# Two-layer conditioned trunk with attention, state-space mixing, MLPs and final RMS norm

A Trainium2 kernel in Tile, and a series of changes to it. Each change is traced through the code, then its result is given.

The kernel keeps 256 tokens of width 2048 in SBUF as two `x` tiles and adds to them a mixer and a squared-ReLU MLP for each of two layers, scaled and gated by vectors computed from the conditioning input. Most weights are streamed by SP into SBUF, split by ScalarE and VectorE into `hi` and `lo` parts, and multiplied on TensorE as three products that are summed in PSUM. The eight PSUM banks are shared as five `accp` and three `misc` slots of one bank each. After the last MLP, `Ending` scales each token by its inverse root mean square and by the row `frow`, and SP stores the result. Engine order comes from the tracked tile accesses and slot releases, with a few explicit issue-order edges in `up_wide`.

## The inputs

The reference program's inputs, by name, type and shape:

~~~text
x: float32 [1, 256, 2048]
c: float32 [1, 2048]
ada_w: float32 [2, 2048, 12288]
ada_b: float32 [2, 12288]
norm_mix: float32 [2, 2048]
norm_ffn: float32 [2, 2048]
ffn_w1: float32 [2, 2048, 8192]
ffn_w2: float32 [2, 8192, 2048]
even_w_in: float32 [1, 2048, 5120]
pool_w: float32 [1, 4, 128, 128]
pool_scale: float32 [1, 512]
even_w_out: float32 [1, 1024, 2048]
ssm_w_in: float32 [1, 2048, 10304]
ssm_conv_w: float32 [1, 4, 6144]
ssm_conv_b: float32 [1, 6144]
ssm_dt_bias: float32 [1, 64]
ssm_a_log: float32 [1, 64]
ssm_d: float32 [1, 64]
ssm_norm: float32 [1, 4096]
ssm_w_out: float32 [1, 4096, 2048]
final_norm: float32 [2048]
~~~

## The kernel

This version passes the check below. Parts that the changes do not touch are left out, as marked.

~~~python
from contextlib import ExitStack, nullcontext
import concourse.bass as bass
import concourse.tile as tile
from concourse import mybir
from concourse.masks import make_identity
from concourse._compat import with_exitstack
F32 = mybir.dt.float32
F32R = mybir.dt.float32r
AF = mybir.ActivationFunctionType
ALU = mybir.AluOpType
PSUM = bass.MemoryType.PSUM
DRAM = bass.MemoryType.DRAM
P = 128
T = 256
D = 2048
KT = D // P
EPS = 1e-6
GROUPS = 8
WINDOWS = (2, 4, 8, 16)
ALIGN, ROOM = 256, 16
MOVING, PAIR, THREE = (0, 0), (16, 0), (16, 16)
C_NMIX, C_NFFN, C_FIN, C_ADAB = 0, 32, 64, 80
C_PSCALE = C_ADAB + 192
C_CW = C_PSCALE + 4
C_CB = C_CW + 192
C_SNORM = C_CB + 48
C_DTB = C_SNORM + 32
C_ALOG = C_DTB + 1
C_SKIP = C_ALOG + 64
C_ALL = C_SKIP + 64
@with_exitstack
def trunk(ctx, tc, xin, cb, fin, adaT, par, m0, m1, tri_in, icnt, pw_in,
          wvq, wq2, wu, wqk, wo, sdt, sx, sz_in, swo, w1, w1w, w2, out):
    nc = tc.nc
    V, S, G, PE, SP = nc.vector, nc.scalar, nc.gpsimd, nc.tensor, nc.sync
    const = ctx.enter_context(tc.tile_pool(name="const", bufs=1))
    wp = ctx.enter_context(tc.tile_pool(name="weights", bufs=4))
    tp = ctx.enter_context(tc.tile_pool(name="temps", bufs=2))
    sp = ctx.enter_context(tc.tile_pool(name="small", bufs=4))
    accp = ctx.enter_context(tc.tile_pool(name="accp", bufs=5, space=PSUM))
    misc = ctx.enter_context(tc.tile_pool(name="miscp", bufs=3, space=PSUM))
    dram = ctx.enter_context(tc.tile_pool(name="scratch", bufs=1, space=DRAM))
    ones = const.tile([P, P], F32, name="ones")
    V.memset(ones, 1.0)
    x = [const.tile([P, D], F32, name=f"x{c}") for c in range(2)]
    cond = const.tile([P, D], F32, name="cond", tag="cond")
# ... lines 47 to 50 left out
    prm = const.tile([P, C_ALL], F32, name="prm")
# ... lines 52 to 54 left out
    tri = const.tile([P, P], F32, name="tri")
    SP.dma_start(tri, tri_in)
    ident = const.tile([P, P], F32, name="ident")
    make_identity(nc, ident)
    mhalf = const.tile([P, 2], F32, name="mhalf")
    V.memset(mhalf, -0.5)
    def xb(b, c):
        return x[c][:, b * 512:(b + 1) * 512]
    def pcol(c, n=1):
        return prm[:, c:c + n]
    SH1, SC1, G1, SH2, SC2, G2 = range(6)
    acc_ada = [const.tile([P, 96], F32, name=f"ada{l}") for l in range(2)]
    mod = [[const.tile([P, KT], F32, name=f"mod{l}_{i}") for i in range(6)] for l in range(2)]
    def ada_tile(l, i, kt):
        raw = wp.tile([P, D], F32, name="raw")
        SP.dma_start(raw, adaT[l, i * KT + kt])
        V.scalar_tensor_tensor(raw, raw, 1.0, cond, op0=ALU.mult, op1=ALU.mult,
                               accum_out=acc_ada[l][:, i * KT + kt:i * KT + kt + 1])
    def ada_finish(l, i, k0, n):
        src = acc_ada[l][:, i * KT + k0:i * KT + k0 + n]
        bias = pcol(C_ADAB + l * 96 + i * KT + k0, n)
        dst = mod[l][i][:, k0:k0 + n]
        if i in (SC1, SC2):
            tmp = sp.tile([P, 4], F32, name="adatmp")
            V.scalar_tensor_tensor(tmp[:, 0:n], src, 1.0, bias, op0=ALU.add, op1=ALU.add)
            V.tensor_tensor(dst, tmp[:, 0:n], pcol((C_NMIX if i == SC1 else C_NFFN) + l * KT + k0, n), op=ALU.mult)
        else:
            V.tensor_tensor(dst, src, bias, op=ALU.add)
    def ada_jobs(l, kinds, n=4):
        jobs = []
        for k0 in range(0, KT, n):
            for kt in range(k0, k0 + n):
                for i in kinds:
                    jobs.append((l, i, kt, n if kt == k0 + n - 1 else 0))
        return jobs
    def ada_run(job):
        l, i, kt, n = job
        ada_tile(l, i, kt)
        if n:
            ada_finish(l, i, kt + 1 - n, n)
            if i in (G1, G2) and kt == KT - 1:
                gate_row(l, i)
    gate, rows = [None], {}
    def gate_row(l, i):
        ps = misc.tile([P, 512], F32, name="mp")
        PE.transpose(ps[0:KT, 0:P], mod[l][i], ident)
        row = tp.tile([P, P], F32, name="grow", tag="corr", bufs=1)
        S.activation(row[0:KT], ps[0:KT, 0:P], AF.Copy)
        dr = dram.tile([KT, P], F32, name=f"g_dr{l}{i}")
        S.dma_start(dr, row[0:KT])
        rows[l, i] = dr
    def load_gate(l, i, tile):
        gate[0] = tile
        SP.dma_start(tile, rows[l, i].partition_broadcast(P))
    def gb(b, g=None):
        g = gate[0][:, b * 4:(b + 1) * 4, :] if g is None else g
        return g.rearrange("p k f -> p (k f)")
    class Feed:
        def __init__(self, jobs, slots, wait=0):
            self.jobs, self.rate = list(jobs), len(jobs) / slots
            self.credit = -wait * self.rate
        def tick(self):
            self.credit += self.rate
            while self.jobs and self.credit >= 1.0 - 1e-9:
                self.credit -= 1.0
                ada_run(self.jobs.pop(0))
        def drain(self, cond=lambda job: True):
            while self.jobs and cond(self.jobs[0]):
                ada_run(self.jobs.pop(0))
    feed = [Feed([], 1)]
    def load(ap, nk, width, off=MOVING):
        raw = wp.tile([P, D], F32, name="raw")
        SP.dma_start(raw[:, 0:nk * width], ap)
        half = nk // 2
        parts = [split(wp, raw[:, s * half * width:(s + 1) * half * width], half, off) for s in range(2)]
        feed[0].tick()
        return parts
    def split(pool, src, rows, off=MOVING):
        n = src.shape[1]
        hi, lo = (pool.tile([P, D // 2 + ROOM], F32R, name=name, align_bytes=ALIGN)[:, o:o + n] for name, o in zip(("hi", "lo"), off))
        S.activation(hi, src, AF.Copy)
        V.tensor_tensor(lo, src, hi.bitcast(F32), op=ALU.subtract)
        return hi.rearrange("p (k w) -> p k w", k=rows), lo.rearrange("p (k w) -> p k w", k=rows), rows
    class Stream:
        def __init__(self, aps, width):
            self.aps, self.width, self.halves, self.raw = aps, width, [], None
        def half(self, i):
            while len(self.halves) <= i:
                n = len(self.halves)
                ap, nk = self.aps[n // 2]
                if n % 2 == 0:
                    self.raw = wp.tile([P, D], F32, name="raw")
                    SP.dma_start(self.raw[:, 0:nk * self.width], ap)
                size = nk // 2 * self.width
                self.halves.append(split(wp, self.raw[:, (n % 2) * size:(n % 2 + 1) * size], nk // 2, PAIR))
                if n % 2:
                    feed[0].tick()
            return self.halves[i]
    def load_row(ap, pool):
        raw = pool.tile([P, D // 2], F32, name="rawh")
        SP.dma_start(raw, ap)
        return split(wp, raw, 1, THREE)
    def mm(acc, hi, lo, r, first, last, one=False, skip=False):
        if one:
            PE.matmul(acc, hi, r[:, 0:T], start=first, stop=False, skip_group_check=skip)
            PE.matmul(acc, hi, r[:, T:2 * T], start=False, stop=False, skip_group_check=skip)
            PE.matmul(acc, lo, r[:, 0:T], start=False, stop=last, skip_group_check=skip)
        else:
            PE.matmul(acc, hi, r, start=first, stop=False)
            PE.matmul(acc[:, T:2 * T], lo, r[:, 0:T], start=False, stop=last)
    def mm_chunk(acc, hi, lo, r, c, first):
        def part(ap):
            return ap.rearrange("p (s c t) -> p s c t", s=2, c=2)[:, :, c, :]
        PE.matmul(part(acc), hi, part(r), start=first and c == 0, stop=False, skip_group_check=True)
        PE.matmul(acc[:, T + c * P:T + (c + 1) * P], lo, r[:, c * P:(c + 1) * P], start=False, stop=False, skip_group_check=True)
    def opening(h, stream, nt, extra=None):
        acc = [accp.tile([P, 512], F32, name="acc") for _ in range(nt)]
        def tiles(kt):
            hi, lo, n = stream.half(kt // 2)
            for t in range(nt):
                ts = slice(t * P, (t + 1) * P)
                yield acc[t], hi[:, kt % 2, ts], lo[:, kt % 2, ts], h(kt)
# ... lines 177 to 185 left out
        for kt in range(8):
            if kt == 1:
                h.piece_of(1, 1)
            if kt in (2, 4, 6):
                stream.half(3 + kt // 2)
            if kt in (2, 6):
                h.piece(2 + kt // 4)
            for a, hi, lo, r in tiles(kt):
                mm_chunk(a, hi, lo, r, 1, False)
            if extra:
                extra(kt)
        for kt in range(8, KT):
            for a, hi, lo, r in tiles(kt):
                PE.matmul(a, hi, r, start=False, stop=False, skip_group_check=True)
                PE.matmul(a[:, T:2 * T], lo, r[:, 0:T], start=False, stop=(kt == KT - 1), skip_group_check=True)
            if extra:
                extra(kt)
        return acc
    def gemm_ws(aps, rhs, width):
        nt = width // P
        acc = [accp.tile([P, 512], F32, name="acc") for _ in range(nt)]
        kt = 0
        total = sum(n for _, n in aps)
        for ap, nk in aps:
            for hi, lo, n in load(ap, nk, width, PAIR):
                for t, j in [(t, j) for t in range(nt) for j in range(n)]:
                    k = kt + j
                    ts = slice(t * P, (t + 1) * P)
                    mm(acc[t], hi[:, j, ts], lo[:, j, ts], rhs(k), k == 0, k == total - 1)
                kt += n
        return acc
    def xs_step(acc, a, hi, lo, first, last, cs=(0, 1)):
        for c in cs:
            ah, al = a[:, c * P:(c + 1) * P], a[:, T + c * P:T + (c + 1) * P]
            PE.matmul(acc[c], ah, hi, start=first, stop=False)
            PE.matmul(acc[c], ah, lo, start=False, stop=False)
            PE.matmul(acc[c], al, hi, start=False, stop=last)
    def gemm_xs(aps, lhs, width, done=None, nx=None):
        acc = [accp.tile([P, 512], F32, name="acc") for _ in range(2)]
        kt = 0
        total = sum(n for _, n in aps)
        for ap, nk in aps[:len(aps) - 2] if done else aps:
            for hi, lo, n in load(ap, nk, width):
                for j in range(n):
                    xs_step(acc, lhs(kt), hi[:, j, :], lo[:, j, :], kt == 0, kt == total - 1)
                    kt += 1
        if done:
            tail = [part for ap, nk in aps[len(aps) - 2:] for part in load(ap, nk, width)]
            for c in range(2):
                for k in range(8):
                    if c:
                        nx.beside(k)
                    hi, lo, n = tail[k // 2]
                    xs_step(acc, lhs(kt + k), hi[:, k % 2, :], lo[:, k % 2, :], kt + k == 0, k == 7, (c,))
                done(acc[c], c)
        return acc
    def chunks(ap, n=4):
        return [(ap[c], n) for c in range(ap.shape[0])]
    def evac(ps, dst):
        S.activation(dst, ps[:, 0:T], AF.Copy)
        V.tensor_tensor(dst, ps[:, T:2 * T], dst, op=ALU.add)
    ssq = [None, None]
    def add_square(b, c):
        if ssq[0] is None:
            ssq[0] = sp.tile([P, 8], F32, name="ssq")
        sq = tp.tile([P, 512], F32, name="sq", tag="gt", bufs=3)
        S.activation(sq, xb(b, c), AF.Square, accum_out=ssq[0][:, b * 2 + c:b * 2 + c + 1])
    def rms_base(n=3):
        t = sp.tile([P, 2], F32, name="sst")
        V.tensor_tensor(t, ssq[0][:, 0:2], ssq[0][:, 2:4], op=ALU.add)
        if n == 3:
            V.tensor_tensor(t, t, ssq[0][:, 4:6], op=ALU.add)
        ssq[1] = sp.tile([P, 2], F32, name="ssb")
        V.tensor_scalar(ssq[1], t, 1.0 / D, EPS, op0=ALU.mult, op1=ALU.add)
    def rms(c, n=3):
        ms = sp.tile([P, 1], F32, name="ms")
        base = ssq[1][:, c:c + 1]
        if n == 2:
            V.scalar_tensor_tensor(ms, ssq[0][:, 4 + c:5 + c], 1.0 / D, base, op0=ALU.mult, op1=ALU.add)
            base = ms
        V.scalar_tensor_tensor(ms, ssq[0][:, 6 + c:7 + c], 1.0 / D, base, op0=ALU.mult, op1=ALU.add)
        if c:
            ssq[0] = None
        r = sp.tile([P, 1], F32, name="rc")
        G.tensor_tensor(r, ms, mhalf[:, 0:1], op=ALU.pow)
        return r
    class Hidden:
        def __init__(self, l, a, b, stream=None, pool=None, base=3):
            self.l, self.a, self.b, self.stream, self.base = l, a, b, stream, base
            self.r, self.h, self.ready = [None, None], [None] * 4, None
            self.xr = pool.tile([P, KT, T], F32, name="xr", bufs=1) if pool else None
        def start(self, c):
            self.r[c] = rms(c, self.base)
        def beside(self, k):
            if self.xr is not None:
                if k == 7:
                    self.turn_out(0, 0)
            elif k in (2, 4):
                self.stream.half(k // 2 - 1)
            elif k == 7:
                self.piece_of(0, 0)
                self.ready = self.scaled(1, 0, True)
        def tile(self, i):
            if self.h[i] is None:
                self.h[i] = const.tile([P, 4, 2 * T], F32R, name=f"h{i}", tag=f"h{i}", align_bytes=ALIGN)
            return self.h[i]
        def scaled(self, i, c, on_act):
            xr = tp.tile([P, 512], F32, name="xr", tag="gt", bufs=3)
            if on_act:
                S.activation(xr, xb(i, c), AF.Copy, scale=self.r[c])
            else:
                V.tensor_scalar(xr, xb(i, c), self.r[c], None, op0=ALU.mult)
            return xr
        def turned(self, i):
            xr = [self.scaled(i, c, c == 1) for c in range(2)]
            out = []
            for j in range(2):
                ps = misc.tile([P, 512], F32, name="mp")
                for k in range(2):
                    for c in range(2):
                        PE.transpose(ps[:, k * T + c * P:k * T + (c + 1) * P],
                                     xr[c][:, (j * 2 + k) * P:(j * 2 + k + 1) * P], ident)
                out.append(ps)
            return out
        def turned_of(self, i, c, on_act=True):
            xr, self.ready = self.ready or self.scaled(i, c, on_act), None
            ps = misc.tile([P, 512], F32, name="mp")
            for k in range(4):
                PE.transpose(ps[:, k * P:(k + 1) * P], xr[:, k * P:(k + 1) * P], ident)
            return ps
        def turn_out(self, i, c):
            ps = self.turned_of(i, c, i % 2 == 0)
            dst = self.xr[:, i * 4:(i + 1) * 4, c * P:(c + 1) * P]
            src = ps.rearrange("p (k t) -> p k t", k=4)
            if i % 2:
                S.activation(dst, src, AF.Copy)
            else:
                self.turned_last = V.tensor_copy(dst, src)
        def affine(self, kt):
            return mod[self.l][self.a][:, kt:kt + 1], mod[self.l][self.b][:, kt:kt + 1]
        def make(self, kt, t, hf=None):
            hf = hf or tp.tile([P, T], F32, name="hf", tag="hf")
            hv = self(kt)
            sc, bi = self.affine(kt)
            S.activation(hv[:, 0:T], t, AF.Identity, bias=bi, scale=sc)
            S.activation(hf, t, AF.Identity, bias=bi, scale=sc)
            V.tensor_tensor(hv[:, T:2 * T], hf, hv[:, 0:T].bitcast(F32), op=ALU.subtract)
            return hf
        def piece(self, i):
            for j, ps in enumerate(self.turned(i)):
                for k in range(2):
                    kt = i * 4 + j * 2 + k
                    self.modulate(kt, ps[:, k * T:(k + 1) * T], 0, T)
        def piece_of(self, i, c):
            ps = self.turned_of(i, c)
            for k in range(4):
                self.modulate(i * 4 + k, ps[:, k * P:(k + 1) * P], c * P, P)
        def modulate(self, kt, src, t0, n):
            hf = tp.tile([P, T], F32, name="hf", tag="hf")[:, 0:n]
            hv = self(kt)
            sc, bi = self.affine(kt)
            hi, lo = hv[:, t0:t0 + n], hv[:, T + t0:T + t0 + n]
            V.tensor_scalar(hf, src, sc, bi, op0=ALU.mult, op1=ALU.add)
            S.activation(hi, hf, AF.Copy)
            V.tensor_tensor(lo, hf, hi.bitcast(F32), op=ALU.subtract)
        def __call__(self, kt):
            return self.tile(kt // 4)[:, kt % 4, :]
    def gated(ps, b, c, g=None):
        t = tp.tile([P, 512], F32, name="gt", tag="gt", bufs=3)
        V.tensor_tensor(t, ps, gb(b, g), op=ALU.mult)
        return V.tensor_tensor(xb(b, c), xb(b, c), t, op=ALU.add)
    class Ending:
        def load(self):
            self.frow = const.tile([P, D], F32, name="cond", tag="cond")
            SP.dma_start(self.frow, fin.partition_broadcast(P))
        def weigh(self, b, c):
            V.tensor_tensor(xb(b, c), xb(b, c), self.frow[:, b * 512:(b + 1) * 512], op=ALU.mult)
        def beside(self, k):
            pass
        def start(self, c):
            r = rms(c)
            for b in (3, 0, 1, 2):
                o = self.out[c][:, b * 512:(b + 1) * 512]
                if b == 3:
                    V.scalar_tensor_tensor(o, xb(b, c), r, self.frow[:, b * 512:(b + 1) * 512], op0=ALU.mult, op1=ALU.mult)
                elif b == 2:
                    V.tensor_scalar(o, xb(b, c), r, None, op0=ALU.mult)
                else:
                    S.activation(o, xb(b, c), AF.Copy, scale=r)
                SP.dma_start(out[c, :, b * 512:(b + 1) * 512], o)
    def up_wide(h, jobs):
# ... lines 377 to 380 left out
        with tc.tile_pool(name="sweep1", bufs=4) as fp:
            acc = [accp.tile([P, 512], F32, name="acc") for _ in range(5)] + [misc.tile([P, 512], F32, name="mp") for _ in range(3)]
            for kt in range(KT):
                for half in range(2):
                    last = h.last_gate if 0 < 2 * kt + half < 4 else h.turned_last
                    if half == 0:
                        h.make(kt, h.xr[:, kt, :])
                    elif jobs:
                        with tc.issue_after(h.turned_last.ins):
                            ada_run(jobs.pop(0))
                    with tc.issue_after(last.ins) if kt + half else nullcontext():
                        hi, lo, _ = load_row(w1w[kt, :, half * 1024:(half + 1) * 1024], fp)
                    for j in range(8):
                        n = half * 8 + j
                        ts = slice(j * P, (j + 1) * P)
                        mm(acc[n // 2][:, (n % 2) * T:(n % 2 + 1) * T], hi[:, 0, ts], lo[:, 0, ts], h(kt),
                           kt == 0 and n % 2 == 0, kt == KT - 1, True, True)
        return acc
    def mlp(l, h, nx, wide=()):
        wacc = up_wide(h, list(wide)) if wide else None
        if wide:
            h.pools.close()
        with tc.tile_pool(name=f"mlp{l}", bufs=2) as mp:
            ym = [mp.tile([P, D], F32, name=f"ym{c}", bufs=1) for c in range(2)]
            hid = {}
            def new_hid(q, b):
                hid[q, b] = mp.tile([P, 4, 2 * T], F32R, name="hid", bufs=5, align_bytes=ALIGN)
                return hid[q, b]
            def new_z():
                return mp.tile([P, T], F32, name="z", bufs=3)
            def squared_relu(src, z, ht, t):
                hi, lo = ht[:, t, 0:T], ht[:, t, T:2 * T]
                S.activation(z, src, AF.Relu)
                S.activation(hi, z, AF.Square)
                S.activation(z, z, AF.Square)
                V.tensor_tensor(lo, z, hi.bitcast(F32), op=ALU.subtract)
            def up(q, b, first=False):
                acc = opening(h, h.stream, 4) if first else gemm_ws(chunks(w1[l, q * 4 + b]), h, 512)
                ht = new_hid(q, b)
                for t in range(4):
                    z = new_z()
                    evac(acc[t], z)
                    squared_relu(z, z, ht, t)
            def down(q, b):
                def done(acc, c):
                    gated(acc, b, c)
                    add_square(b, c)
                    if b == 3:
                        nx.start(c)
                    elif isinstance(nx, Ending):
                        nx.weigh(b, c)
                aps, lhs = chunks(w2[l, q, b]), lambda k: hid[q, k // 4][:, k % 4, :]
                if q == 3 and b == 3:
                    feed[0].drain()
                    rms_base()
                    gemm_xs(aps, lhs, 512, done, nx)
                    return
                acc = gemm_xs(aps, lhs, 512)
                for c in range(2):
                    yv = ym[c][:, b * 512:(b + 1) * 512]
                    if q == 0:
                        S.activation(yv, acc[c], AF.Copy)
                    elif q < 3:
                        V.tensor_tensor(yv, acc[c], yv, op=ALU.add)
                        if q == 2:
                            V.tensor_tensor(yv, yv, gb(b), op=ALU.mult)
                            V.tensor_tensor(xb(b, c), xb(b, c), yv, op=ALU.add)
                    else:
                        done(acc[c], c)
            if wide:
                for b in range(4):
# ... lines 452 to 454 left out
                up(1, 0)
            else:
                for b in range(4):
                    up(0, b, first=(b == 0))
            for q in range(4):
                if q == 3 and isinstance(nx, Ending):
                    nx.load()
                    nx.out = ym
                if q == 1:
                    feed[0].drain(lambda job: job[0] == l)
                    load_gate(l, G2, mp.tile([P, KT, P], F32, name="gate", bufs=1))
# ... lines 466 to 471 left out
    def mixer0(ctx0, jobs2, following):
        maskp = ctx0.enter_context(tc.tile_pool(name="maskp", bufs=1, side="right"))
        mask0 = maskp.tile([P, 384], F32, name="mask0")
        mask1 = maskp.tile([P, 768], F32, name="mask1")
        inv = maskp.tile([P, 4, 16], F32, name="inv")
        pw = maskp.tile([P, 4, P], F32, name="pw")
        vt = [[maskp.tile([P, 512], F32, name=f"v{g}{c}") for c in range(2)] for g in range(3)]
        with tc.tile_pool(name="sweep0", bufs=4) as fp:
# ... lines 480 to 485 left out
            vacc = [[(accp.tile([P, 512], F32, name="acc") if g * 2 + c < 5 else misc.tile([P, 512], F32, name="mp"))
                     for c in range(2)] for g in range(3)]
            qacc = [misc.tile([P, 512], F32, name="mp") for _ in range(2)]
            jobs = ada_jobs(0, (SC1, SH1), 1)
            full = {}
            part = [tp.tile([P, 512], F32, name="part", tag="gt", bufs=3) for _ in range(2)]
            def half_row(kt, half):
                raw = fp.tile([P, D // 2], F32, name="rawh")
# ... lines 494 to 517 left out
            def quarter(acc, t):
                return acc[t // 2][:, (t % 2) * T:(t % 2 + 1) * T]
            def key_rows(step):
                if step % 2 == 0:
                    full["keys"] = load(wqk[0, step // 2], 4, 512, THREE)
                hi, lo, _ = full["keys"][step % 2]
                for j in range(2):
                    k = step * 2 + j
                    for t in range(4):
                        ts = slice(t * P, (t + 1) * P)
                        mm(quarter(kacc, t), hi[:, j, ts], lo[:, j, ts], h(k), k == 0 and t % 2 == 0, k == KT - 1, True, True)
            def values_out(g):
                for c in range(2):
                    S.activation(vt[g][c], vacc[g][c], AF.Copy)
            for kt in range(KT):
# ... lines 533 to 535 left out
                if kt == KT // 2:
                    for t in range(4):
                        S.activation(quarter(part, t), quarter(qacc, t), AF.Copy)
                    kacc = [misc.tile([P, 512], F32, name="mp") for _ in range(2)]
# ... lines 540 to 548 left out
        with tc.tile_pool(name="mix0", bufs=2) as mp:
# ... lines 550 to 553 left out
            catp = ctx0.enter_context(tc.tile_pool(name="catp", bufs=1, side="right"))
            cat_a = catp.tile([P, 4, 2 * T], F32R, name="cat_a", align_bytes=ALIGN)
            cat_p = catp.tile([P, 4, 2 * T], F32R, name="cat_p", align_bytes=ALIGN)
            wins = [mp.tile([P, 16 + T], F32, name=f"win{i}", bufs=1) for i in range(4)]
            for w in wins:
                G.memset(w[:, 0:16], 0.0)
            def head(pr, par, qk):
                hd = 2 * pr + par
                sl = slice(par * 64, par * 64 + 64)
                s0 = mp.tile([P, 384], F32, name="s0")
                s1 = mp.tile([P, 768], F32, name="s1")
                mx = mp.tile([P, 4], F32, name="mx")
                nb = mp.tile([P, 2], F32, name="nb")
                den = mp.tile([P, 2], F32, name="den")
                rden = mp.tile([P, 2], F32, name="rden")
                ps = misc.tile([P, 512], F32, name="mp")
# ... lines 570 to 572 left out
                ps = misc.tile([P, 512], F32, name="mp")
# ... lines 574 to 576 left out
                ps = misc.tile([P, 512], F32, name="mp")
# ... lines 578 to 586 left out
                pt = mp.tile([P, 9 * P], F32, name="pt")
# ... lines 588 to 593 left out
                for i0, i1 in ((0, 4), (4, 8), (8, 9)):
                    ps = misc.tile([P, 512], F32, name="mp")
# ... lines 596 to 599 left out
                o = misc.tile([P, 512], F32, name="mp")
# ... lines 601 to 607 left out
            def new_qk():
                return mp.tile([P, T], F32, name="qk", bufs=9)
# ... lines 610 to 630 left out
            for gi in range(4):
# ... lines 632 to 634 left out
                for j in range(gi + 1):
                    n = wins[2 + j % 2]
                    V.tensor_tensor(n[:, 16:], s[:, 16:], s[:, 16 - (1 << j):16 + T - (1 << j)], op=ALU.add)
                    s = n
                d = mp.tile([P, T], F32, name="dif", bufs=1)
                V.scalar_tensor_tensor(d, s[:, 16:], 1.0 / WINDOWS[gi], u[:, 16:], op0=ALU.mult, op1=ALU.subtract)
                f = mp.tile([P, 16], F32, name="fix")
                V.tensor_tensor(f, s[:, 16:32], inv[:, gi, :], op=ALU.mult)
                V.tensor_tensor(d[:, 0:16], f, u[:, 16:32], op=ALU.subtract)
                ps = misc.tile([P, 512], F32, name="mp")
                PE.matmul(ps[:, 0:T], pw[:, gi, :], d, start=True, stop=True)
                scol = pcol(C_PSCALE + gi)
                S.activation(cat_p[:, gi, 0:T], ps[:, 0:T], AF.Copy, scale=scol)
                V.scalar_tensor_tensor(cat_p[:, gi, T:2 * T], ps[:, 0:T], scol, cat_p[:, gi, 0:T].bitcast(F32),
                                       op0=ALU.mult, op1=ALU.subtract)
        nx = following()
        for b0 in (0, 2):
            acc = [[accp.tile([P, 512], F32, name="acc") for _ in range(2)] for _ in range(2)]
            if b0 == 0:
                load_gate(0, G1, const.tile([P, KT, P], F32, name="gate", tag="h3", align_bytes=ALIGN))
            for i, cat in enumerate((cat_a, cat_p)):
                parts = []
                for b in (b0, b0 + 1):
                    parts.append(load(wo[b, i], 4, 512))
                if i and b0:
                    feed[0].drain()
                    rms_base(2)
                for cs in ((0,), (1,)) if i and b0 else ((0, 1),):
                    for b in (b0, b0 + 1):
                        for k in range(4):
                            if cs == (1,):
                                nx.beside((b - b0) * 4 + k)
                            hi, lo, n = parts[b - b0][k // 2]
                            xs_step(acc[b - b0], cat[:, k, :], hi[:, k % 2, :], lo[:, k % 2, :],
                                    i == 0 and k == 0, i == 1 and k == 3, cs)
                        if i:
                            for c in cs:
                                nx.last_gate = gated(acc[b - b0][c], b, c)
                                add_square(b, c)
                    if i and b0:
                        nx.start(cs[0])
        return nx
    pair = [0]
    def mixer1(h, nx):
        with tc.tile_pool(name="mix1", bufs=2) as mp:
            acc, first = dt_and_first(h, mp)
            H = 64
            def t64(name, tag, bufs):
                return mp.tile([P, T], F32, name=name, tag=tag, bufs=bufs)[0:H]
            v, s, s2, po = (t64(n, "bc", 4) for n in ("dt_v", "dt_s", "dt_s2", "dt_po"))
            av, e, aT = (t64(n, "xs", 5) for n in ("dt_av", "dt_e", "aT"))
            corr = tp.tile([P, T], F32, name="corr", bufs=1)
            S.activation(corr[0:H], acc[0:H, T:2 * T], AF.Copy)
            V.scalar_tensor_tensor(v, acc[0:H, 0:T], prm[0:H, C_DTB:C_DTB + 1], corr[0:H], op0=ALU.add, op1=ALU.add)
            S.activation(av, v, AF.Abs)
            S.activation(e, av, AF.Exp, scale=-1.0)
            V.tensor_scalar(s2, e, 2.0, None, op0=ALU.add)
            V.reciprocal(s, s2)
            V.tensor_tensor(s, s, e, op=ALU.mult)
            V.tensor_tensor(s2, s, s, op=ALU.mult)
            V.tensor_scalar(po, s2, 1.0 / 19.0, None, op0=ALU.mult)
            for n in (17, 15, 13, 11, 9, 7, 5, 3):
                V.scalar_tensor_tensor(po, po, 1.0 / n, s2, op0=ALU.add, op1=ALU.mult)
            V.scalar_tensor_tensor(po, po, 1.0, s, op0=ALU.add, op1=ALU.mult)
            S.activation(v, v, AF.Relu)
            V.scalar_tensor_tensor(v, po, 2.0, v, op0=ALU.mult, op1=ALU.add)
            ea = mp.tile([P, H], F32, name="ea", bufs=1)
            S.activation(ea, pcol(C_ALOG, H), AF.Exp)
            dtok, atok = [], []
            wend = mp.tile([P, H], F32, name="wend", bufs=1)
            expa = mp.tile([P, H], F32, name="expa", bufs=1)
            for c in range(2):
                ps = misc.tile([P, 512], F32, name="mp")
                PE.transpose(ps[:, 0:H], v[:, c * P:(c + 1) * P], ident[0:H, 0:H])
                dk = mp.tile([P, H], F32, name=f"dtok{c}", bufs=1)
                S.activation(dk, ps[:, 0:H], AF.Copy)
                da = mp.tile([P, H], F32, name="da", bufs=1)
                V.scalar_tensor_tensor(da, dk, -1.0, ea, op0=ALU.mult, op1=ALU.mult)
                ps = misc.tile([P, 512], F32, name="mp")
# ... lines 714 to 717 left out
                ak = mp.tile([P, H], F32, name=f"atok{c}", bufs=1)
# ... lines 719 to 728 left out
            a_dr = dram.tile([H, T], F32, name="a_dr")
            S.dma_start(a_dr, aT)
            def conv_silu(ps, ch, dst):
                xp = mp.tile([P, 3 + T], F32, name="xp")
                G.memset(xp[:, 0:3], 0.0)
                evac(ps, xp[:, 3:])
                cv = mp.tile([P, T], F32, name="cv")
                S.activation(cv, xp[:, 0:T], AF.Identity, bias=pcol(C_CB + ch), scale=pcol(C_CW + ch))
                for j in range(1, 4):
                    V.scalar_tensor_tensor(cv, xp[:, j:j + T], pcol(C_CW + j * 48 + ch), cv, op0=ALU.mult, op1=ALU.add)
                S.activation(dst, cv, AF.Silu)
            def b8(ap):
                return ap.unsqueeze(2).to_broadcast([P, 8, 64])
            def v8(ap):
                return ap.rearrange("p (h e) -> p h e", h=8)
            yn = {}
            def group(g):
                bt = mp.tile([P, T], F32, name="bc", tag="bc", bufs=4)
                ct = mp.tile([P, T], F32, name="bc", tag="bc", bufs=4)
                xs = [mp.tile([P, T], F32, name="xs", tag="xs", bufs=5) for _ in range(4)]
                hs = slice(g * 8, g * 8 + 8)
                em = []
                for c in range(2):
                    a = mp.tile([P, 8, P], F32, name="em", bufs=3)
# ... lines 753 to 761 left out
                ps = misc.tile([P, 512], F32, name="mp")
                for c in range(2):
                    PE.matmul(ps[:, c * P:(c + 1) * P], bt[:, c * P:(c + 1) * P], ct[:, c * P:(c + 1) * P], start=True, stop=True)
                cbm = mp.tile([P, 2, P], F32, name="cbm", bufs=1)
# ... lines 766 to 768 left out
                ps = misc.tile([P, 512], F32, name="mp")
                PE.transpose(ps[:, 0:P], bt[:, 0:P], ident)
                btok = mp.tile([P, P], F32, name="btok", bufs=1)
# ... lines 772 to 776 left out
                xe = mp.tile([P, 512], F32, name="xe", tag="xe", bufs=3)
                for c in range(2):
                    ps = misc.tile([P, 512], F32, name="mp")
                    for t in range(4):
                        PE.transpose(ps[:, t * P:(t + 1) * P], xs[t][:, c * P:(c + 1) * P], ident)
                    a = mp.tile([P, 512], F32, name="xdt")
# ... lines 783 to 785 left out
                    d = mp.tile([P, 512], F32, name="xd")
# ... lines 787 to 789 left out
                ps = misc.tile([P, 512], F32, name="mp")
                PE.matmul(ps, btok, xe, start=True, stop=True)
                hin = mp.tile([P, 512], F32, name="hin", tag="xe", bufs=3)
                S.activation(hin, ps, AF.Copy)
                yd = xd
                for c in range(2):
                    ps = misc.tile([P, 512], F32, name="mp")
# ... lines 797 to 799 left out
                ps = misc.tile([P, 512], F32, name="mp")
                PE.matmul(ps, ct[:, P:T], hin, start=True, stop=True)
                yo = mp.tile([P, 512], F32, name="yo", tag="xe", bufs=3)
                V.tensor_tensor(v8(yo), v8(ps), b8(expa[:, hs]), op=ALU.mult)
                V.tensor_tensor(yd[1], yd[1], yo, op=ALU.add)
                acc = gemm_xs(chunks(sz_in[g]), h, 512)
                if g == GROUPS - 1:
                    ynt = const.tile([P, 4, 2 * T], F32R, name="h3", tag="h3", align_bytes=ALIGN)
                else:
                    ynt = mp.tile([P, 4, 2 * T], F32R, name="yn", bufs=3, align_bytes=ALIGN)
                yn[g] = ynt
                ss = sp.tile([P, 2], F32, name="ss")
                for c in range(2):
                    sz = mp.tile([P, 512], F32, name="sz", tag="xe", bufs=3)
                    S.activation(sz, acc[c], AF.Silu)
                    V.tensor_tensor(yd[c], yd[c], sz, op=ALU.mult)
                    S.activation(sz, yd[c], AF.Square, accum_out=ss[:, c:c + 1])
                ms = sp.tile([P, 2], F32, name="ms")
                V.tensor_scalar(ms, ss, 1.0 / 512, EPS, op0=ALU.mult, op1=ALU.add)
                r = sp.tile([P, 2], F32, name="r")
                G.tensor_tensor(r, ms, mhalf, op=ALU.pow)
                for c in range(2):
                    S.activation(yd[c], yd[c], AF.Copy, scale=r[:, c:c + 1])
                for t in range(4):
                    ps = misc.tile([P, 512], F32, name="mp")
# ... lines 825 to 829 left out
            def w_out(j):
                for b in range(4):
                    if j == 3 and b == 3:
                        rms_base()
                    last = j == 3 and b == 3
                    def block_gate():
                        gt = mp.tile([P, 4, P], F32, name="gate", bufs=1)
                        SP.dma_start(gt, rows[1, G1][b * 4:(b + 1) * 4, :].partition_broadcast(P))
                        return gt
                    def done(acc, c):
                        gated(acc, b, c, gt)
                        if j == 3:
                            add_square(b, c)
                        if last:
                            nx.start(c)
                    aps, lhs = [(swo[j, b, i], 4) for i in range(2)], lambda k: yn[2 * j + k // 4][:, k % 4, :]
                    if last:
                        feed[0].drain()
                        gt = block_gate()
                        gemm_xs(aps, lhs, 512, done, nx)
                    else:
                        acc = gemm_xs(aps, lhs, 512)
                        gt = block_gate()
                        for c in range(2):
                            done(acc[c], c)
            for step in (0, 1, 2, "o0", 3, 4, "o1", 5, 6, 7, "o2", "o3"):
                if isinstance(step, int):
                    group(step)
                else:
                    w_out(int(step[1]))
    def dt_and_first(h, pool):
        def dt():
            raw = wp.tile([P, D], F32, name="raw")[:, 0:KT * 64]
            SP.dma_start(raw, sdt)
            dh, dl = (pool.tile([P, KT * 64], F32R, name=n, tag="em", bufs=3) for n in ("dh", "dl"))
            S.activation(dh, raw, AF.Copy)
            V.tensor_tensor(dl, raw, dh.bitcast(F32), op=ALU.subtract)
            acc = accp.tile([P, 512], F32, name="acc")
            box.append(acc)
            def step(kt):
                r, ks = h(kt), slice(kt * 64, (kt + 1) * 64)
                PE.matmul(acc[0:64], dh[:, ks], r, start=(kt == 0), stop=False)
                PE.matmul(acc[0:64, T:2 * T], dl[:, ks], r[:, 0:T], start=False, stop=(kt == KT - 1))
            return step
        box = []
        first = opening(h, h.stream, 3, dt)
        return box[0], first
    for b in range(4):
        for c in range(2):
# ... lines 879 to 883 left out
    def wide_input():
        pools = ExitStack()
        h = Hidden(0, SC2, SH2, pool=pools.enter_context(tc.tile_pool(name="turn", bufs=1)), base=2)
        h.pools = pools
        return h
# ... lines 889 to 897 left out
def layout(inputs):
    import numpy as np
    a = {k: np.asarray(v) for k, v in inputs.items()}
    f32 = np.float32
    def cols(v):
        v = v.reshape(-1)
        return v.reshape(-1, P).T
    def blocks(w, order=None, width=512, nk=4):
        if order is not None:
            w = w[:, order]
        k, n = w.shape
        w = w.reshape(k // (P * nk), nk, P, n // width, width)
        return np.ascontiguousarray(w.transpose(3, 0, 2, 1, 4)).reshape(n // width, k // (P * nk), P, nk * width)
# ... lines 911 to 960 left out
_INS = ["xin", "cb", "fin", "adaT", "par", "m0", "m1", "tri", "icnt", "pw", "wvq", "wq2", "wu", "wqk", "wo", "sdt", "sx", "sz", "swo", "w1", "w1w", "w2"]
def kernel(**inputs):
# ... lines 963 to 968 left out
    for name in _INS:
        arr = np.ascontiguousarray(ins[name])
        arrays[f"in_{name}_dram"] = arr
        args.append(nc.dram_tensor(f"in_{name}_dram", arr.shape, mybir.dt.from_np(arr.dtype), kind="ExternalInput").ap())
    out = nc.dram_tensor("out_0_dram", (2, P, D), F32, kind="ExternalOutput").ap()
# ... lines 974 to 979 left out
~~~

## The check

Each version is built for the chip and then run in the instruction-level simulator with its race detector on. The run must end, and the outputs must be finite and agree with the reference within bounds. A version can fail by a data race (a PSUM bank conflict among them), a semaphore race, a deadlock, NaN or inf, wrong values, a read of memory that it has not written, or a refusal by the build. The simulator fills memory that was never written with NaN and refuses most reads of bytes that still belong to an earlier tile. Tile gives a tile its slot at its first write; tiles of one tag take their slots in the order in which the code first writes them, while other ready work may be reordered; a deadlock over slots is found when the kernel is built.

## Change 1, to the kernel above

~~~diff
--- before.py
+++ after.py
@@ -217,11 +217,14 @@
     def xs_step(acc, a, hi, lo, first, last, cs=(0, 1)):
         for c in cs:
             ah, al = a[:, c * P:(c + 1) * P], a[:, T + c * P:T + (c + 1) * P]
-            PE.matmul(acc[c], ah, hi, start=first, stop=False)
-            PE.matmul(acc[c], ah, lo, start=False, stop=False)
-            PE.matmul(acc[c], al, hi, start=False, stop=last)
+            for ps, n in acc[c]:
+                h, l = hi[:, n], lo[:, n]
+                PE.matmul(ps[:, n], ah, h, start=first, stop=False)
+                PE.matmul(ps[:, n], ah, l, start=False, stop=False)
+                PE.matmul(ps[:, n], al, h, start=False, stop=last)
     def gemm_xs(aps, lhs, width, done=None, nx=None):
-        acc = [accp.tile([P, 512], F32, name="acc") for _ in range(2)]
+        halves = [slice(0, T), slice(T, 2 * T)] if isinstance(nx, Ending) else [slice(0, 512)]
+        acc = [[(accp.tile([P, 512], F32, name="acc"), n) for n in (halves if c else [slice(0, 512)])] for c in range(2)]
         kt = 0
         total = sum(n for _, n in aps)
         for ap, nk in aps[:len(aps) - 2] if done else aps:
@@ -232,24 +235,26 @@
         if done:
             tail = [part for ap, nk in aps[len(aps) - 2:] for part in load(ap, nk, width)]
             for c in range(2):
-                for k in range(8):
-                    if c:
-                        nx.beside(k)
-                    hi, lo, n = tail[k // 2]
-                    xs_step(acc, lhs(kt + k), hi[:, k % 2, :], lo[:, k % 2, :], kt + k == 0, k == 7, (c,))
-                done(acc[c], c)
-        return acc
+                for one in acc[c]:
+                    for k in range(8):
+                        if c:
+                            nx.beside(k)
+                        hi, lo, _ = tail[k // 2]
+                        xs_step({c: [one]}, lhs(kt + k), hi[:, k % 2, :], lo[:, k % 2, :], kt + k == 0, k == 7, (c,))
+                    done(one[0], c, one[1], one is acc[c][-1])
+        return [one[0][0] for one in acc]
     def chunks(ap, n=4):
         return [(ap[c], n) for c in range(ap.shape[0])]
     def evac(ps, dst):
         S.activation(dst, ps[:, 0:T], AF.Copy)
         V.tensor_tensor(dst, ps[:, T:2 * T], dst, op=ALU.add)
     ssq = [None, None]
-    def add_square(b, c):
+    def add_square(b, c, cols=slice(0, 512)):
         if ssq[0] is None:
             ssq[0] = sp.tile([P, 8], F32, name="ssq")
         sq = tp.tile([P, 512], F32, name="sq", tag="gt", bufs=3)
-        S.activation(sq, xb(b, c), AF.Square, accum_out=ssq[0][:, b * 2 + c:b * 2 + c + 1])
+        n = b * 2 + c - (cols == slice(0, T))
+        S.activation(sq[:, cols], xb(b, c)[:, cols], AF.Square, accum_out=ssq[0][:, n:n + 1])
     def rms_base(n=3):
         t = sp.tile([P, 2], F32, name="sst")
         V.tensor_tensor(t, ssq[0][:, 0:2], ssq[0][:, 2:4], op=ALU.add)
@@ -257,13 +262,12 @@
             V.tensor_tensor(t, t, ssq[0][:, 4:6], op=ALU.add)
         ssq[1] = sp.tile([P, 2], F32, name="ssb")
         V.tensor_scalar(ssq[1], t, 1.0 / D, EPS, op0=ALU.mult, op1=ALU.add)
-    def rms(c, n=3):
+    def rms(c, n=3, parts=1):
         ms = sp.tile([P, 1], F32, name="ms")
         base = ssq[1][:, c:c + 1]
-        if n == 2:
-            V.scalar_tensor_tensor(ms, ssq[0][:, 4 + c:5 + c], 1.0 / D, base, op0=ALU.mult, op1=ALU.add)
+        for i in ([4 + c] if n == 2 else []) + list(range(7 + c - parts, 7 + c)):
+            V.scalar_tensor_tensor(ms, ssq[0][:, i:i + 1], 1.0 / D, base, op0=ALU.mult, op1=ALU.add)
             base = ms
-        V.scalar_tensor_tensor(ms, ssq[0][:, 6 + c:7 + c], 1.0 / D, base, op0=ALU.mult, op1=ALU.add)
         if c:
             ssq[0] = None
         r = sp.tile([P, 1], F32, name="rc")
@@ -350,10 +354,10 @@
             V.tensor_tensor(lo, hf, hi.bitcast(F32), op=ALU.subtract)
         def __call__(self, kt):
             return self.tile(kt // 4)[:, kt % 4, :]
-    def gated(ps, b, c, g=None):
-        t = tp.tile([P, 512], F32, name="gt", tag="gt", bufs=3)
-        V.tensor_tensor(t, ps, gb(b, g), op=ALU.mult)
-        return V.tensor_tensor(xb(b, c), xb(b, c), t, op=ALU.add)
+    def gated(ps, b, c, g=None, cols=slice(0, 512)):
+        t = tp.tile([P, 512], F32, name="gt", tag="gt", bufs=3)[:, cols]
+        V.tensor_tensor(t, ps[:, cols], gb(b, g)[:, cols], op=ALU.mult)
+        return V.tensor_tensor(xb(b, c)[:, cols], xb(b, c)[:, cols], t, op=ALU.add)
     class Ending:
         def load(self):
             self.frow = const.tile([P, D], F32, name="cond", tag="cond")
@@ -363,7 +367,7 @@
         def beside(self, k):
             pass
         def start(self, c):
-            r = rms(c)
+            r = rms(c, parts=1 + c)
             for b in (3, 0, 1, 2):
                 o = self.out[c][:, b * 512:(b + 1) * 512]
                 if b == 3:
@@ -422,10 +426,10 @@
                     evac(acc[t], z)
                     squared_relu(z, z, ht, t)
             def down(q, b):
-                def done(acc, c):
-                    gated(acc, b, c)
-                    add_square(b, c)
-                    if b == 3:
+                def done(acc, c, cols=slice(0, 512), last=True):
+                    gated(acc, b, c, None, cols)
+                    add_square(b, c, cols)
+                    if b == 3 and last:
                         nx.start(c)
                     elif isinstance(nx, Ending):
                         nx.weigh(b, c)
@@ -665,7 +669,7 @@
                             if cs == (1,):
                                 nx.beside((b - b0) * 4 + k)
                             hi, lo, n = parts[b - b0][k // 2]
-                            xs_step(acc[b - b0], cat[:, k, :], hi[:, k % 2, :], lo[:, k % 2, :],
+                            xs_step([[(ps, slice(0, 512))] for ps in acc[b - b0]], cat[:, k, :], hi[:, k % 2, :], lo[:, k % 2, :],
                                     i == 0 and k == 0, i == 1 and k == 3, cs)
                         if i:
                             for c in cs:
@@ -836,7 +840,7 @@
                         gt = mp.tile([P, 4, P], F32, name="gate", bufs=1)
                         SP.dma_start(gt, rows[1, G1][b * 4:(b + 1) * 4, :].partition_broadcast(P))
                         return gt
-                    def done(acc, c):
+                    def done(acc, c, cols=None, last_cols=True):
                         gated(acc, b, c, gt)
                         if j == 3:
                             add_square(b, c)
~~~

The change splits the c=1 part of the last `down` product before `Ending` into two column halves, each with its own `accp` tile, gating, square sum and call of `done`. Two things are to be checked: whether each column of `xb(3, 1)` meets `frow` exactly once and only after its gating and squaring, and whether `rms(0)` reads column 6 of `ssq[0]` before the first half rewrites it.

For c=1 the last product calls `done` twice, first with columns 0:256 and `last` False, then with 256:512 and True. In the first call `if b == 3 and last:` is false, so control falls to `elif isinstance(nx, Ending):`, which holds, and `nx.weigh(b, c)` runs. `weigh` multiplies all 512 columns of `xb(3, 1)` by `frow`, while columns 256:512 are still ungated.

The second call adds its gated product to weighed values and squares that sum into column 7. Then `start(1)` multiplies block 3 by `self.frow` again. Columns 0:256 carry `frow` twice, and 256:512 carry it twice on the old residual. The wrong column 7 also falsifies `r` for every column of `x[1]`.

`add_square(3, 0)` writes index 6, and its `done` calls `start(0)`, where `rms(0)` reads `range(6, 7)`. The first c=1 half writes 7 - 1 = 6 later in the code, and the tracked accesses of `ssq[0]` hold that write behind the read. This place is in order; the double weighing makes the output wrong.

Verdict: it gives wrong values.

Result: the version gave wrong values.

~~~text
output 0 (1, 256, 2048): relative error 7.487e-01 (under 2e-2 is asked for); farthest at (0, 201, 1709): 177.63645935058594 for 58.78720474243164
~~~

## Change 2, to the kernel above

~~~diff
--- before.py
+++ after.py
@@ -217,11 +217,14 @@
     def xs_step(acc, a, hi, lo, first, last, cs=(0, 1)):
         for c in cs:
             ah, al = a[:, c * P:(c + 1) * P], a[:, T + c * P:T + (c + 1) * P]
-            PE.matmul(acc[c], ah, hi, start=first, stop=False)
-            PE.matmul(acc[c], ah, lo, start=False, stop=False)
-            PE.matmul(acc[c], al, hi, start=False, stop=last)
+            for ps, n in acc[c]:
+                h, l = hi[:, n], lo[:, n]
+                PE.matmul(ps[:, n], ah, h, start=first, stop=False)
+                PE.matmul(ps[:, n], ah, l, start=False, stop=False)
+                PE.matmul(ps[:, n], al, h, start=False, stop=last)
     def gemm_xs(aps, lhs, width, done=None, nx=None):
-        acc = [accp.tile([P, 512], F32, name="acc") for _ in range(2)]
+        halves = [slice(0, T), slice(T, 2 * T)] if isinstance(nx, Ending) else [slice(0, 512)]
+        acc = [[(accp.tile([P, 512], F32, name="acc"), n) for n in (halves if c else [slice(0, 512)])] for c in range(2)]
         kt = 0
         total = sum(n for _, n in aps)
         for ap, nk in aps[:len(aps) - 2] if done else aps:
@@ -232,24 +235,26 @@
         if done:
             tail = [part for ap, nk in aps[len(aps) - 2:] for part in load(ap, nk, width)]
             for c in range(2):
-                for k in range(8):
-                    if c:
-                        nx.beside(k)
-                    hi, lo, n = tail[k // 2]
-                    xs_step(acc, lhs(kt + k), hi[:, k % 2, :], lo[:, k % 2, :], kt + k == 0, k == 7, (c,))
-                done(acc[c], c)
-        return acc
+                for one in acc[c]:
+                    for k in range(8):
+                        if c:
+                            nx.beside(k)
+                        hi, lo, _ = tail[k // 2]
+                        xs_step({c: [one]}, lhs(kt + k), hi[:, k % 2, :], lo[:, k % 2, :], kt + k == 0, k == 7, (c,))
+                    done(one[0], c, one[1], one is acc[c][-1])
+        return [one[0][0] for one in acc]
     def chunks(ap, n=4):
         return [(ap[c], n) for c in range(ap.shape[0])]
     def evac(ps, dst):
         S.activation(dst, ps[:, 0:T], AF.Copy)
         V.tensor_tensor(dst, ps[:, T:2 * T], dst, op=ALU.add)
     ssq = [None, None]
-    def add_square(b, c):
+    def add_square(b, c, cols=slice(0, 512)):
         if ssq[0] is None:
             ssq[0] = sp.tile([P, 8], F32, name="ssq")
         sq = tp.tile([P, 512], F32, name="sq", tag="gt", bufs=3)
-        S.activation(sq, xb(b, c), AF.Square, accum_out=ssq[0][:, b * 2 + c:b * 2 + c + 1])
+        n = b * 2 + c - (cols == slice(0, T))
+        S.activation(sq[:, cols], xb(b, c)[:, cols], AF.Square, accum_out=ssq[0][:, n:n + 1])
     def rms_base(n=3):
         t = sp.tile([P, 2], F32, name="sst")
         V.tensor_tensor(t, ssq[0][:, 0:2], ssq[0][:, 2:4], op=ALU.add)
@@ -257,13 +262,12 @@
             V.tensor_tensor(t, t, ssq[0][:, 4:6], op=ALU.add)
         ssq[1] = sp.tile([P, 2], F32, name="ssb")
         V.tensor_scalar(ssq[1], t, 1.0 / D, EPS, op0=ALU.mult, op1=ALU.add)
-    def rms(c, n=3):
+    def rms(c, n=3, parts=1):
         ms = sp.tile([P, 1], F32, name="ms")
         base = ssq[1][:, c:c + 1]
-        if n == 2:
-            V.scalar_tensor_tensor(ms, ssq[0][:, 4 + c:5 + c], 1.0 / D, base, op0=ALU.mult, op1=ALU.add)
+        for i in ([4 + c] if n == 2 else []) + list(range(7 + c - parts, 7 + c)):
+            V.scalar_tensor_tensor(ms, ssq[0][:, i:i + 1], 1.0 / D, base, op0=ALU.mult, op1=ALU.add)
             base = ms
-        V.scalar_tensor_tensor(ms, ssq[0][:, 6 + c:7 + c], 1.0 / D, base, op0=ALU.mult, op1=ALU.add)
         if c:
             ssq[0] = None
         r = sp.tile([P, 1], F32, name="rc")
@@ -350,10 +354,10 @@
             V.tensor_tensor(lo, hf, hi.bitcast(F32), op=ALU.subtract)
         def __call__(self, kt):
             return self.tile(kt // 4)[:, kt % 4, :]
-    def gated(ps, b, c, g=None):
-        t = tp.tile([P, 512], F32, name="gt", tag="gt", bufs=3)
-        V.tensor_tensor(t, ps, gb(b, g), op=ALU.mult)
-        return V.tensor_tensor(xb(b, c), xb(b, c), t, op=ALU.add)
+    def gated(ps, b, c, g=None, cols=slice(0, 512)):
+        t = tp.tile([P, 512], F32, name="gt", tag="gt", bufs=3)[:, cols]
+        V.tensor_tensor(t, ps[:, cols], gb(b, g)[:, cols], op=ALU.mult)
+        return V.tensor_tensor(xb(b, c)[:, cols], xb(b, c)[:, cols], t, op=ALU.add)
     class Ending:
         def load(self):
             self.frow = const.tile([P, D], F32, name="cond", tag="cond")
@@ -363,7 +367,7 @@
         def beside(self, k):
             pass
         def start(self, c):
-            r = rms(c)
+            r = rms(c, parts=1 + c)
             for b in (3, 0, 1, 2):
                 o = self.out[c][:, b * 512:(b + 1) * 512]
                 if b == 3:
@@ -422,11 +426,12 @@
                     evac(acc[t], z)
                     squared_relu(z, z, ht, t)
             def down(q, b):
-                def done(acc, c):
-                    gated(acc, b, c)
-                    add_square(b, c)
+                def done(acc, c, cols=slice(0, 512), last=True):
+                    gated(acc, b, c, None, cols)
+                    add_square(b, c, cols)
                     if b == 3:
-                        nx.start(c)
+                        if last:
+                            nx.start(c)
                     elif isinstance(nx, Ending):
                         nx.weigh(b, c)
                 aps, lhs = chunks(w2[l, q, b]), lambda k: hid[q, k // 4][:, k % 4, :]
@@ -665,7 +670,7 @@
                             if cs == (1,):
                                 nx.beside((b - b0) * 4 + k)
                             hi, lo, n = parts[b - b0][k // 2]
-                            xs_step(acc[b - b0], cat[:, k, :], hi[:, k % 2, :], lo[:, k % 2, :],
+                            xs_step([[(ps, slice(0, 512))] for ps in acc[b - b0]], cat[:, k, :], hi[:, k % 2, :], lo[:, k % 2, :],
                                     i == 0 and k == 0, i == 1 and k == 3, cs)
                         if i:
                             for c in cs:
@@ -836,7 +841,7 @@
                         gt = mp.tile([P, 4, P], F32, name="gate", bufs=1)
                         SP.dma_start(gt, rows[1, G1][b * 4:(b + 1) * 4, :].partition_broadcast(P))
                         return gt
-                    def done(acc, c):
+                    def done(acc, c, cols=None, last_cols=True):
                         gated(acc, b, c, gt)
                         if j == 3:
                             add_square(b, c)
~~~

The change computes the c=1 part of the last `down` product before `Ending` as two column halves in separate `accp` tiles, with `done` called per half and `nx.start` on the last. Two things are to be checked: whether column 6 of `ssq[0]` keeps the c=0 sum until `rms(0)` has read it, and whether the three `acc` tiles get slots and accumulate independently of one another.

`add_square(3, 0)` gets full columns, so `n` is 6. Its `done` then calls `nx.start(0)`, where `rms(0)` with `parts=1` reads `range(6, 7)`. Later in the code the first c=1 half writes 7 - 1 = 6 and the second writes 7. These are accesses of one tile, so ScalarE's rewrite waits for VectorE's read, and `rms(1)` with `parts=2` adds 6 and 7. On the first half `if b == 3:` is taken with `last` False, so nothing is weighed; block 3 of `x[1]` meets `frow` only in `start(1)`.

`accp` has five one-bank slots and this product takes three, first written at `kt == 0` in the order of their `tile()` calls. Earlier holders are freed by readers that stand earlier in the code. Each tile opens with `start=first` at step 0 alone; the tail runs steps 8 to 15. The Trainium skill, "PSUM — Partial Sum Buffer", says that `first_mm` clears bits only in its own bank, so no opening disturbs another sum. Gating the first half reads a bank that the second half never writes.

Verdict: it passes the check.

Result: the version passed the check.

## Change 3, to the kernel above

~~~diff
--- before.py
+++ after.py
@@ -382,14 +382,12 @@
             acc = [accp.tile([P, 512], F32, name="acc") for _ in range(5)] + [misc.tile([P, 512], F32, name="mp") for _ in range(3)]
             for kt in range(KT):
                 for half in range(2):
-                    last = h.last_gate if 0 < 2 * kt + half < 4 else h.turned_last
                     if half == 0:
                         h.make(kt, h.xr[:, kt, :])
                     elif jobs:
                         with tc.issue_after(h.turned_last.ins):
                             ada_run(jobs.pop(0))
-                    with tc.issue_after(last.ins) if kt + half else nullcontext():
-                        hi, lo, _ = load_row(w1w[kt, :, half * 1024:(half + 1) * 1024], fp)
+                    hi, lo, _ = load_row(w1w[kt, :, half * 1024:(half + 1) * 1024], fp)
                     for j in range(8):
                         n = half * 8 + j
                         ts = slice(j * P, (j + 1) * P)
~~~

The change removes the `tc.issue_after(last.ins)` edges around `load_row` in `up_wide`, leaving the scheduler to place the row loads and splits. Two things are to be checked: whether the `hi` and `lo` slots that `load_row` needs can be released without work queued behind the waiting split, and whether tile accesses alone order `load_row`, `h.make` and the matmuls as their data requires.

`hi` and `lo` are tags of `wp` with four slots each, and `load_row` takes one of each per row, so the split of row n reuses the slots of row n-4. Such a slot is freed only after all its readers: for `hi` the subtraction in `split` and 16 of row n-4's 24 matmuls from `mm`, for `lo` the other 8. Those matmuls need `h(kt)`, so `h.make`, which the code writes before that row's matmuls. Since a slot is given at the first write, after that release, `make` and the matmuls of row n-4 already stand in their queues ahead of the new split. The first four rows take slots whose earlier readers the code writes before these rows. Nothing that frees a slot is stuck behind its waiter.

The removed edges fix issue order and carry no semaphore. SP writes `rawh`, ScalarE reads it into `hi`, VectorE reads both into `lo`, and TensorE reads these and `h(kt)`; each step is a tracked tile access. `start` falls on even `n` at `kt` 0. The odd `n` shares that bank of one tile, whose same-bank accesses are kept in code order, so it overwrites where bits are clear, and later rows add.

Verdict: it passes the check.

Result: the version passed the check.

## Change 4, on top of change 2

~~~diff
--- before.py
+++ after.py
@@ -214,35 +214,34 @@
                     mm(acc[t], hi[:, j, ts], lo[:, j, ts], rhs(k), k == 0, k == total - 1)
                 kt += n
         return acc
-    def xs_step(acc, a, hi, lo, first, last, cs=(0, 1)):
+    def xs_step(acc, a, hi, lo, first, last, cs=(0, 1), cols=slice(0, 512), part=False):
         for c in cs:
             ah, al = a[:, c * P:(c + 1) * P], a[:, T + c * P:T + (c + 1) * P]
-            for ps, n in acc[c]:
-                h, l = hi[:, n], lo[:, n]
-                PE.matmul(ps[:, n], ah, h, start=first, stop=False)
-                PE.matmul(ps[:, n], ah, l, start=False, stop=False)
-                PE.matmul(ps[:, n], al, h, start=False, stop=last)
+            PE.matmul(acc[c][:, cols], ah, hi[:, cols], start=first, stop=False, skip_group_check=part)
+            PE.matmul(acc[c][:, cols], ah, lo[:, cols], start=False, stop=False, skip_group_check=part)
+            PE.matmul(acc[c][:, cols], al, hi[:, cols], start=False, stop=last, skip_group_check=part)
     def gemm_xs(aps, lhs, width, done=None, nx=None):
-        halves = [slice(0, T), slice(T, 2 * T)] if isinstance(nx, Ending) else [slice(0, 512)]
-        acc = [[(accp.tile([P, 512], F32, name="acc"), n) for n in (halves if c else [slice(0, 512)])] for c in range(2)]
+        ending = isinstance(nx, Ending)
+        acc = [accp.tile([P, 512], F32, name="acc") for _ in range(2)]
         kt = 0
         total = sum(n for _, n in aps)
         for ap, nk in aps[:len(aps) - 2] if done else aps:
             for hi, lo, n in load(ap, nk, width):
                 for j in range(n):
-                    xs_step(acc, lhs(kt), hi[:, j, :], lo[:, j, :], kt == 0, kt == total - 1)
+                    xs_step(acc, lhs(kt), hi[:, j, :], lo[:, j, :], kt == 0, kt == total - 1 or ending and kt == total - 9)
                     kt += 1
         if done:
             tail = [part for ap, nk in aps[len(aps) - 2:] for part in load(ap, nk, width)]
             for c in range(2):
-                for one in acc[c]:
+                halves = [slice(0, T), slice(T, 2 * T)] if c and ending else [slice(0, 512)]
+                for n, cols in enumerate(halves):
                     for k in range(8):
                         if c:
                             nx.beside(k)
                         hi, lo, _ = tail[k // 2]
-                        xs_step({c: [one]}, lhs(kt + k), hi[:, k % 2, :], lo[:, k % 2, :], kt + k == 0, k == 7, (c,))
-                    done(one[0], c, one[1], one is acc[c][-1])
-        return [one[0][0] for one in acc]
+                        xs_step(acc, lhs(kt + k), hi[:, k % 2, :], lo[:, k % 2, :], kt + k == 0, k == 7, (c,), cols, ending)
+                    done(acc[c], c, cols, n == len(halves) - 1)
+        return acc
     def chunks(ap, n=4):
         return [(ap[c], n) for c in range(ap.shape[0])]
     def evac(ps, dst):
@@ -670,7 +669,7 @@
                             if cs == (1,):
                                 nx.beside((b - b0) * 4 + k)
                             hi, lo, n = parts[b - b0][k // 2]
-                            xs_step([[(ps, slice(0, 512))] for ps in acc[b - b0]], cat[:, k, :], hi[:, k % 2, :], lo[:, k % 2, :],
+                            xs_step(acc[b - b0], cat[:, k, :], hi[:, k % 2, :], lo[:, k % 2, :],
                                     i == 0 and k == 0, i == 1 and k == 3, cs)
                         if i:
                             for c in cs:
~~~

The change puts both column halves of the final c=1 product into one `acc` tile, stopping the full-width group before the tail and passing `skip_group_check` in the tail. Two things are to be checked: whether the tail matmuls add to the earlier partial sums in both halves, and whether `gated` reading columns `0:T` is kept apart from the second half's matmuls in that bank.

The steps before the tail write all 512 columns of `acc[1]`, with `start` at `kt == 0`, so every column's `has_written` bit is set. Their last step is `total - 9`, where `stop` is now given. In this product's tail `kt` is 8, so `kt + k == 0` is never true and no matmul there has `start`. The Trainium skill, "PSUM — Partial Sum Buffer", says that `last_mm` has no observable effect and that a matmul without `first_mm` adds where the bit is set. Both halves therefore add to their own columns, and the first half's matmuls leave columns 256:512 untouched. `skip_group_check=part` lets the closed group be continued.

After eight steps on columns 0:256, `done` has VectorE read `ps[:, cols]` in `gated`; the second half's matmuls come later in the code and write the same bank. Accesses of one tile are tracked by bank, so those matmuls wait for the read although the columns are disjoint, and no collision arises. The read finds a finished half, and the second half's `gated` follows its own eight steps.

Verdict: it passes the check.

Result: the version passed the check.

## Change 5, on top of change 2

~~~diff
--- before.py
+++ after.py
@@ -367,7 +367,7 @@
         def beside(self, k):
             pass
         def start(self, c):
-            r = rms(c, parts=1 + c)
+            r = rms(c)
             for b in (3, 0, 1, 2):
                 o = self.out[c][:, b * 512:(b + 1) * 512]
                 if b == 3:
@@ -386,14 +386,12 @@
             acc = [accp.tile([P, 512], F32, name="acc") for _ in range(5)] + [misc.tile([P, 512], F32, name="mp") for _ in range(3)]
             for kt in range(KT):
                 for half in range(2):
-                    last = h.last_gate if 0 < 2 * kt + half < 4 else h.turned_last
                     if half == 0:
                         h.make(kt, h.xr[:, kt, :])
                     elif jobs:
                         with tc.issue_after(h.turned_last.ins):
                             ada_run(jobs.pop(0))
-                    with tc.issue_after(last.ins) if kt + half else nullcontext():
-                        hi, lo, _ = load_row(w1w[kt, :, half * 1024:(half + 1) * 1024], fp)
+                    hi, lo, _ = load_row(w1w[kt, :, half * 1024:(half + 1) * 1024], fp)
                     for j in range(8):
                         n = half * 8 + j
                         ts = slice(j * P, (j + 1) * P)
~~~

The change makes `Ending.start` call `rms(c)` with its default `parts` and removes the `tc.issue_after(last.ins)` edges around `load_row` in `up_wide`. Two things are to be checked: whether the `hi` and `lo` slots can be released without work queued behind a waiting split, and whether the mean square that `rms(1)` forms covers every column of `x[1]` exactly once.

`wp` gives `hi` and `lo` four slots each, so the split of row n reuses those of row n-4. They are freed after row n-4's matmuls, which need the `h.make` written before them. A slot is given at the first write, after that release, so `make` and those matmuls are queued ahead of the new split. The removed edges carried issue order only, and data order rests on the tile accesses. This place holds.

For block 3 of `x[1]` the sums are still split: the first half writes column 7 - 1 = 6 of `ssq[0]`, the second writes column 7. `rms(c)` now has `parts=1`, so for c=1 the loop runs over `range(7, 8)`. `ssq[1]` covers the 1536 columns of blocks 0 to 2, and column 7 adds 256. The 256 columns 1536 to 1791 enter no sum, since nothing reads column 6 after its rewrite. For columns of equal energy the mean square is 7/8 of its value and `r` is about 1.07 times too large. `start(1)` applies that `r` to all four blocks, so the second 128 tokens come out scaled wrongly.

Verdict: it gives wrong values.

Result: the version gave wrong values.

~~~text
output 0 (1, 256, 2048): relative error 5.139e-02 (under 2e-2 is asked for); farthest at (0, 229, 1206): 79.49938201904297 for 73.81289672851562
~~~
